# A change to a kernel

A Trainium2 kernel in raw Bass. Each change is traced through the code before it is run; then its result is given, and at the end why.

## The inputs

From the reference program:

~~~python
D_MODEL = 1024
BATCH = 1
SEQ = 512
DEPTH = 1
DEC_BATCH = 8
DEC_SEQ = 4
PAST_LEN = 4096
PAGE_SIZE = 128
MLA_HEADS = 8
QK_NOPE_DIM = 64
QK_ROPE_DIM = 32
V_HEAD_DIM = 64
Q_LORA_RANK = 384
KV_LORA_RANK = 256
KV_CACHE_DIM = KV_LORA_RANK + QK_ROPE_DIM
ROPE_THETA = 10000.0
MLA_SCALE = (QK_NOPE_DIM + QK_ROPE_DIM) ** -0.5
Q_BLOCK = 128
LRU_WIDTH = D_MODEL // 2
LRU_BLOCKS = 8
LRU_BLOCK_DIM = LRU_WIDTH // LRU_BLOCKS
LRU_C = 8.0
CONV_WIDTH = 4
MIX_OUT = MLA_HEADS * V_HEAD_DIM + LRU_WIDTH
IN_PROJ_DIM = Q_LORA_RANK + KV_LORA_RANK + QK_ROPE_DIM + 2 * LRU_WIDTH
IN_SPLITS = (Q_LORA_RANK, Q_LORA_RANK + KV_LORA_RANK, Q_LORA_RANK + KV_LORA_RANK + QK_ROPE_DIM,
             Q_LORA_RANK + KV_LORA_RANK + QK_ROPE_DIM + LRU_WIDTH)
N_MEM = 256
MEM_HEADS = 4
MEM_HEAD_DIM = D_MODEL // MEM_HEADS
D_FF = 4 * D_MODEL
EPS = 1e-6
F32 = jnp.float32
kernel_name = "hybrid_mla_rglru_memory_decode_step"
~~~

The reference program's inputs, by name, type and shape:

~~~text
x_prompt: float32 [1, 512, 1024]
x_sample: float32 [8, 4, 1024]
cache_mla: float32 [1, 320, 128, 288]
cache_mem_k: float32 [1, 8, 256, 4, 256]
cache_mem_v: float32 [1, 8, 256, 4, 256]
state_lru_h: float32 [1, 8, 512]
state_conv: float32 [1, 8, 3, 512]
page_table: int32 [8, 32]
mem_prompt: float32 [1, 256, 1024]
norm_mix_g: float32 [1, 1024]
w_in: float32 [1, 1024, 1696]
q_norm_g: float32 [1, 384]
w_q_up: float32 [1, 384, 768]
kv_norm_g: float32 [1, 256]
w_uk: float32 [1, 256, 8, 64]
w_uv: float32 [1, 256, 8, 64]
conv_w: float32 [1, 4, 512]
conv_b: float32 [1, 512]
lru_w_a: float32 [1, 8, 64, 64]
lru_b_a: float32 [1, 512]
lru_w_x: float32 [1, 8, 64, 64]
lru_b_x: float32 [1, 512]
lru_lambda: float32 [1, 512]
w_out: float32 [1, 1024, 1024]
norm_mem_g: float32 [1, 1024]
mem_norm_g: float32 [1, 1024]
w_mem_q: float32 [1, 1024, 1024]
w_mem_k: float32 [1, 1024, 1024]
w_mem_v: float32 [1, 1024, 1024]
w_mem_o: float32 [1, 1024, 1024]
norm_mlp_g: float32 [1, 1024]
w_up: float32 [1, 1024, 4096]
w_down: float32 [1, 4096, 1024]
final_norm_g: float32 [1024]
~~~

## The kernel

This version passes the check below. Parts that the changes do not touch are left out, as marked.

~~~python
import concourse.bass as bass
from concourse import mybir
from contextlib import ExitStack
# ... lines 4 to 9 stand in the diff
D, TP, BD, TD = 1024, 512, 8, 4
TS = BD * TD
T = TP + TS
HALF = T // 2
KD = D // 128
PAGES, PAGE, POOL = 32, 128, 320
H, DN, DR, DV = 8, 64, 32, 64
QR, CR = 384, 256
ROW = CR + DR
LW = 512
NW = LW // 128
# ... lines 21 to 24 left out
EPS = 1e-6
# ... lines 26 to 31 stand in the diff
for _name, _rows in (("norm_mix_g", 8), ("norm_mem_g", 8), ("mem_norm_g", 8), ("norm_mlp_g", 8), ("final_norm_g", 8),
# ... lines 33 to 38 left out
U_OUT, U_MQ, U_MO, U_MLP = 36, 44, 52, 60
T_IN, T_MK, T_MV, T_QU, T_UV, T_UK = 0, 14, 22, 30, 38, 42
T_OUT, T_MQ, T_MO, T_MLP = 46, 54, 62, 70
IN_COLS = [0, 128, 256, 384, 512, 576] + [QR + CR + DR + 128 * i for i in range(8)]
NORMS = [("XT", KD), ("c", 2), ("q", 3), ("XT", KD), ("XT", KD), ("XT", KD)]
NORM_BASE = [sum(k for _, k in NORMS[:i]) for i in range(len(NORMS))]
# ... lines 45 to 52 left out
def build(nc, x_prompt, x_sample, cache_mla, cache_mem_k, cache_mem_v, state_lru_h, state_conv, page_table,
# ... lines 54 to 59 left out
    ctx = ExitStack()
    with ctx:
        def sem(name):
            return ctx.enter_context(nc.semaphore(name))
        base = (nc.sbuf_base + 63) // 64 * 64
        top = [base]
        def at(name, shape, dt, offset):
            return nc.alloc_sbuf_tensor_at(name, shape, dt, offset=offset)
        def keep(name, shape, dt=F32):
            n = 4
            for s in shape[1:]:
                n *= s
            o = top[0]
            top[0] += (n + 31) // 32 * 32
            return at(name, shape, dt, o)
# ... lines 75 to 80 stand in the diff
        causal = keep("causal", [128, 128])
        newmask = keep("newmask", [TS, BD, 32])
        vec = keep("vec", [128, NVEC])
# ... lines 84 to 89 stand in the diff
        whi = keep("whi", [128, 2, 1024], F32R)
        wlo = keep("wlo", [128, 2, 1024], F32R)
        memKT = keep("memKT", [128, KD, M])
        memV = keep("memV", [128, 2, D])
        P0 = top[0]
        xs = at("xs", [128, 5, D], F32, P0)
        mT_hi = at("mT_hi", [128, KD, M], F32R, P0 + 20480)
        mT_lo = at("mT_lo", [128, KD, M], F32R, P0 + 20480 + 8192)
        xc = at("xc", [128, NW, T], F32, P0)
# ... lines 99 to 105 stand in the diff
        lxs = at("lxs", [128, NW, BD, 7], F32, M0 + 8256)
        gate = at("gate", [128, NW, T], F32, M0 + 9152)
# ... lines 108 to 110 left out
        cn = at("cn", [128, 2, T], F32, M0 + 37440)
        kr = at("kr", [128, T], F32, M0 + 41792)
        cn_hi = at("cn_hi", [128, 2, T], F32R, M0 + 43968)
        cn_lo = at("cn_lo", [128, 2, T], F32R, M0 + 48320)
        Q0 = M0 + 52672
# ... lines 116 to 122 left out
        R0 = Q0 + 17408
        knat = at("knat", [128, 2, 2, 128], F32, R0)
        vtr = at("vtr", [128, 2, M], F32, R0 + 2048)
# ... lines 126 to 132 stand in the diff
        nrs = [at(f"nrs{j}", [128, T], F32, o) for j, o in enumerate((M0, M0 + 8704, M0 + 8704))]
        ntb = [at(f"ntb{j}", [128, 2, T], F32, o) for j, o in enumerate((M0 + 2176, M0 + 10880, M0 + 10880))]
        Kb = at("Kb", [128, 4, TP], F32, M0)
        vn = at("vn", [128, 4, 512], F32, M0 + 8192)
# ... lines 137 to 157 stand in the diff
        mss = at("mss", [128, 8, 128], F32, M0 + 18432)
# ... lines 159 to 167 left out
        gps = ctx.enter_context(nc.psum_tensor("gps", [128, 4, 512], F32))
# ... lines 169 to 175 stand in the diff
        tile_free = [sem("tile_free0"), sem("tile_free1")]
        dve_step, act_step = sem("dve_step"), sem("act_step")
        small_set = sem("small_set")
        vec_T, vec_ok = sem("vec_T"), sem("vec_ok")
        xt_T, xt_a, xt_d = sem("xt_T"), sem("xt_a"), sem("xt_d")
        nm_sqa, nm_sqd, nm_used, nm_var, nm_rs, nm_t, nm_hi, nm_lo = (
# ... lines 182 to 187 left out
        gl_sq, gl_z, gl_e, gl_t, gl_hi, gl_lo = (sem(f"gelu_{s}") for s in ("sq", "z", "e", "t", "hi", "lo"))
        tail_ok, tail_T, tail_ev = sem("tail_ok"), sem("tail_T"), sem("tail_ev")
        sp_e, sp_1, sp_l, sp_ok = (sem(f"softplus_{s}") for s in ("e", "one", "ln", "ok"))
        q_raw, q_swap, q_ok = sem("q_raw"), sem("q_swap"), sem("q_ok")
        row_T, row_ev, row_out = sem("row_T"), sem("row_ev"), [sem("row_out0"), sem("row_out1"), sem("row_outs")]
        v_ok, k_rope, k_ok = sem("v_ok"), sem("k_rope"), sem("k_ok")
# ... lines 194 to 204 stand in the diff
            sem(f"ks_{s}") for s in ("T", "ea", "ed", "S", "max", "mT", "diag", "bc", "sub", "p", "sum", "den",
                                     "pv", "o", "hi", "lo"))
        qm_a = sem("qm_ok")
        res_ok = sem("res_ok")
        mlp_sq, mlp_hi, mlp_lo = sem("mlp_sq"), sem("mlp_hi"), sem("mlp_lo")
        y_T, y_a, y_d, y_out = sem("y_T"), sem("y_a"), sem("y_d"), [sem("y_out0"), sem("y_out1")]
# ... lines 211 to 220 left out
        wuk_v = w_uk[0].rearrange("(k p) h d -> p k (h d)", p=128)
# ... lines 222 to 227 stand in the diff
            for i in range(4):
                sp.dma_start(xs[:, i, :], x_prompt[0, 128 * i:128 * i + 128, :]).then_inc(x_in[i], 16)
                if i == 0:
                    for name, src in (("norm_mix_g", norm_mix_g[0]), ("norm_mem_g", norm_mem_g[0]),
# ... lines 232 to 236 left out
                        sp.dma_start(vecrow[o:o + n, :], src.rearrange("(a n) -> a n", n=128)).then_inc(vec_in, 16)
# ... lines 238 to 241 left out
            sp.dma_start(xs[0:TS, 4, :], x_sample.rearrange("b t n -> (b t) n")).then_inc(x_in[4], 16)
# ... lines 243 to 249 stand in the diff
                k = src.shape[1]
                sp.dma_start(wraw[:, u % 2, 0:n].rearrange("p (k n) -> p k n", k=k), src).then_inc(raw_in[u % 2], 16)
# ... lines 252 to 269 left out
            load_unit(U_UV, wuv_v, 1024)
# ... lines 271 to 299 stand in the diff
            for i in range(2, 8):
# ... lines 301 to 305 left out
            for n in range(2, 16):
# ... lines 307 to 309 left out
                src = cache_mem_k[0, n] if n < 8 else cache_mem_v[0, n - 8]
# ... lines 311 to 325 left out
            for i in range(5):
# ... lines 327 to 330 left out
                else:
                    sp.dma_start(y_sample.rearrange("b t n -> (b t) n"), yn[0:TS, 0, :]).then_inc(y_out[0], 16)
            sp.wait_ge(y_out[0], 48)
            sp.wait_ge(y_out[1], 32)
        @block.gpsimd
# ... lines 336 to 341 stand in the diff
                    pool.wait_ge(tile_done, used)
                pool.sem_inc(pool_go, 1)
                nc.gpsimd.tensor_scalar(whi[:, slot, 0:n], wraw[:, slot, 0:n], 1.0, 1.0, ALU.mult, ALU.mult
                                        ).then_inc(pool_step, 1)
# ... lines 346 to 368 stand in the diff
# ... lines 369 to 371 left out
        def _(pe):
# ... lines 373 to 540 left out
            for n in range(4 * H + 3):
# ... lines 542 to 561 left out
                if m >= 0 and m % 4 == 3:
# ... lines 563 to 567 left out
                    for kt in range(4):
# ... lines 569 to 575 stand in the diff
                    mm = nc.tensor.transpose(aux[0:64, g, 128 * i:128 * i + 128], wuk[:, c, 64 * h:64 * h + 64],
                                             ident[:, :])
                mm.then_inc(wk_T, 1)
            pe.wait_ge(wk_ev, 4)
            for h in range(H):
                for c in range(2):
                    mm = nc.tensor.matmul(gps[:, 0, (c * H + h) * TS:(c * H + h + 1) * TS],
                                          wukT[:, h, 128 * c:128 * c + 128], q[0:64, h, TP:T],
# ... lines 584 to 669 stand in the diff
                    mm = nc.tensor.matmul(aux[r:r + 64, 0, TS * (h // 2):TS * (h // 2) + TS],
# ... lines 671 to 673 left out
# ... lines 674 to 681 stand in the diff
# ... lines 682 to 792 left out
        def _(act):
            count = [0]
            def step(ins):
                count[0] += 1
                ins.then_inc(act_step, 1)
                act.wait_ge(act_step, count[0])
# ... lines 799 to 978 left out
            for n in range(4 * H + 3):
# ... lines 980 to 999 left out
                if m >= 0 and m % 8 == 7:
                    j = m // 8
                    act.wait_ge(at_pv, 2 * j + 2)
                    nc.scalar.copy(act_hi[:, j, 0:TP], gps[:, 3, :]).then_inc(at_hi, 1)
            act.wait_ge(at_lo, 4)
            for g in range(4):
# ... lines 1006 to 1036 stand in the diff
            def big_norm(j, bi, res, used):
# ... lines 1038 to 1105 left out
        def _(dve):
            count = [0]
            loop = [0]
            def step(ins):
                count[0] += 1
                ins.then_inc(dve_step, 1)
                dve.wait_ge(dve_step, loop[0] + count[0])
# ... lines 1113 to 1115 left out
            V.tensor_copy(st[:, :, :], aux[:, 3, 0:128].rearrange("p (w n) -> p w n", w=NW)).then_inc(vec_ok, 1)
            dve.wait_ge(vec_ok, 1)
            for i in range(5):
                n = 128 if i < 4 else TS
                dve.wait_ge(xt_T, 2 * i + 2)
# ... lines 1121 to 1126 stand in the diff
                    if n >= 2:
# ... lines 1128 to 1262 left out
            for n in range(4 * H + 3):
# ... lines 1264 to 1280 left out
                if m >= 0 and m % 8 == 7:
                    j = m // 8
                    dve.wait_ge(at_hi, j + 1)
# ... lines 1284 to 1296 stand in the diff
                                    gps[:, 0, c * 256:c * 256 + 256].rearrange("p (h b t) -> p h b t", h=H, t=TD))
# ... lines 1298 to 1398 stand in the diff
            def residual(t, k, done):
                dve.wait_ge(tile_done, t + 1)
                x = halves(XT[:, k, :])
                step(V.tensor_tensor(x, gps[:, 2 * (t % 2):2 * (t % 2) + 2, 0:HALF], x, ALU.add))
                dve.sem_inc(tile_free[t % 2], 1)
# ... lines 1404 to 1500 left out
            dve.sem_inc(res_ok, 1)
            big_norm(5, 2, "final_norm_g", False)
            for i in range(5):
                n = 128 if i < 4 else TS
                dve.wait_ge(y_T, 2 * i + 2)
# ... lines 1506 to 1512 stand in the diff
# ... lines 1513 to 1549 left out
~~~

## The check

Each version is built for the chip and then run in the instruction-level simulator with its race detector on. The run must end, and the outputs must be finite and agree with the reference within bounds. A version can fail by a data race, a semaphore race, a deadlock, NaN or inf, wrong values, a read of memory that it has not written, or a refusal by the build. The simulator fills memory that was never written with NaN and refuses most reads of bytes that still belong to an earlier tile.

## Change 1, to the kernel above

~~~diff
--- before.py
+++ after.py
@@ -4,6 +4,7 @@
 F32 = mybir.dt.float32
 F32R = mybir.dt.float32r
 I32 = mybir.dt.int32
+U32 = mybir.dt.uint32
 ALU = mybir.AluOpType
 ACT = mybir.ActivationFunctionType
 AX = mybir.AxisListType.X
@@ -26,6 +27,7 @@
 MLA_SCALE = float((DN + DR) ** -0.5)
 MEM_SCALE = float(MD ** -0.5)
 A_N = 4 * H
+NH = 2 * BD
 GELU_1 = 1.5957691216057308
 GELU_3 = GELU_1 * 0.044715
 VEC, _n = {}, 0
@@ -75,6 +77,7 @@
         XT = keep("XT", [128, KD, T])
         ident = keep("ident", [128, 128])
         ones = keep("ones", [128, 128])
+        COS0 = top[0]
         cosT = keep("cosT", [128, T])
         sinT = keep("sinT", [128, T])
         swap = keep("swap", [128, DR])
@@ -84,6 +87,9 @@
         st = keep("st", [128, NW, 32])
         nba = keep("nba", [128, 8])
         spl = keep("spl", [128, 2, NW])
+        ptw = keep("ptw", [128, 16], I32)
+        lane = keep("lane", [128, 1], I32)
+        idx = keep("idx", [128, 16], U32)
         act_hi = keep("act_hi", [128, KD, T], F32R)
         act_lo = keep("act_lo", [128, KD, T], F32R)
         wraw = keep("wraw", [128, 2, 1024])
@@ -99,7 +105,7 @@
         lt = at("lt", [128, 4, T], F32, P0 + 8704)
         rstd_qc = at("rstd_qc", [128, T], F32, P0 + 17408)
         tail = at("tail", [128, NW, 48], F32, P0 + 17408 + 2176)
-        pg = at("pg", [128, 2, 16, ROW], F32, P0)
+        pg = at("pg", [128, 3, 16, ROW], F32, P0)
         kc = at("kc", [128, 2, 2, D], F32, P0)
         M0 = P0 + 36864
         lx = at("lx", [128, NW, TP + 3], F32, M0)
@@ -126,7 +132,6 @@
         rowp = at("rowp", [128, 2, ROW], F32, R0)
         rows_s = at("rows_s", [TS, ROW], F32, R0 + 2304)
         assert R0 + 4096 <= nc.sbuf_usable_end, (R0 + 4096, nc.sbuf_usable_end)
-        ptb = cosT[0:1, 0:BD * PAGES].bitcast(I32)
         tnat = at("tnat", [48, LW], F32, M0 + 9152)
         ntq = at("ntq", [128, T], F32, M0 + 11200)
         nsq = [at(f"nsq{j}", [128, 4, T], F32, o) for j, o in enumerate((Q0 + 4096 - 1536, M0, M0))]
@@ -137,21 +142,33 @@
         pb = at("pb", [128, 2, 512], F32, M0 + 16384)
         pT = at("pT", [128, 2, 4, 512], F32, M0 + 20480)
         sm = at("sm", [128, 3, 32], F32, M0 + 36864)
-        ep = at("ep", [128, 2, 16, 32], F32, M0)
-        cT = at("cT", [128, 2, 1152], F32, M0 + 4096)
-        qlat = at("qlat", [128, 2, BD, 32], F32, M0 + 13312)
-        qrope = at("qrope", [128, BD, 32], F32, M0 + 15360)
-        latcur = at("latcur", [128, 2, 2, 32], F32, M0 + 16384)
-        ropecur = at("ropecur", [128, 2, 4, 32], F32, M0 + 16896)
-        ctxa = at("ctxa", [128, 2, BD, 32], F32, M0 + 17920)
-        wuv = at("wuv", [128, 2, 512], F32, M0 + 19968)
-        wuk = at("wuk", [128, 2, 512], F32, M0 + 24064)
-        wukT = at("wukT", [64, H, CR], F32, M0 + 28160)
-        ropc = at("ropc", [128, 2, 128], F32, M0 + 36352)
-        es = at("es", [128, 20, 32], F32, M0 + 43968)
-        krz = at("krz", [128, TS], F32, M0 + 43968 + 2560)
-        diag = at("diag", [32, 32], F32, M0 + 43968 + 2688)
-        gmx = at("gmx", [32, 2], F32, M0 + 43968 + 2816)
+        cT = at("cT", [128, 2, 2048], F32, M0 + 18432)
+        ropT = at("ropT", [128, 512], F32, M0 + 34816)
+        wuk = at("wuk", [128, 2, 512], F32, M0 + 18432)
+        wukT = at("wukT", [64, H, CR], F32, M0 + 22528)
+        pn = at("pn", [128, 2, 32], F32, M0 + 36864)
+        sl = at("sl", [128, 2, 2, BD], F32, M0 + 37120)
+        nm = at("nm", [128, 16], F32, M0 + 37248)
+        sn = at("sn", [128, 2, 2], F32, M0 + 37312)
+        nmn = at("nmn", [128, 2], F32, M0 + 37344)
+        pTs = at("pTs", [128, 512], F32, M0 + 37440)
+        ropc = at("ropc", [128, 4, 128], F32, M0 + 39488)
+        qrc = at("qrc", [128, BD * 32], F32, M0 + 30720)
+        ctxn = at("ctxn", [128, 512], F32, M0 + 41792)
+        qlat = at("qlat", [128, 2, BD, 32], F32, M0 + 43968)
+        qropez = at("qropez", [128, BD, 128], F32, M0 + 46016)
+        ps = [at("ps0", [128, 512], F32, M0 + 50112), at("ps1", [128, 512], F32, R0)]
+        pick = at("pick", [128, 32], F32, M0 + 52160)
+        wuv = at("wuv", [128, 2, 512], F32, COS0)
+        ctxh = at("ctxh", [128, NH, CR], F32, Q0)
+        pnT = at("pnT", [32, 256], F32, Q0 + 16384)
+        ml = at("ml", [32, 2, 9, BD], F32, M0 + 18432)
+        wt = at("wt", [32, 9, BD], F32, M0 + 19072)
+        mx = at("mx", [32, BD], F32, M0 + 19456)
+        wq = at("wq", [128, 18], F32, M0 + 19520)
+        wd = at("wd", [128, 16, 32], F32, M0 + 19648)
+        fin = at("fin", [128, 2, CR], F32, M0 + 21760)
+        ctxa = at("ctxa", [128, 2, BD, 32], F32, M0 + 23808)
         mp = at("mp", [128, 2, M], F32, M0)
         mpT = at("mpT", [128, 2, 2, 512], F32, M0 + 2048)
         kcT = at("kcT", [128, 4, 4, 128], F32, M0 + 10240)
@@ -169,7 +186,7 @@
         aux = ctx.enter_context(nc.psum_tensor("aux", [128, 4, 512], F32))
         const_in, vec_in, state_in, lruw_in = sem("const_in"), sem("vec_in"), sem("state_in"), sem("lruw_in")
         x_in = [sem(f"x_in{i}") for i in range(5)]
-        mem_in, wabs_in, pt_in = sem("mem_in"), sem("wabs_in"), sem("pt_in")
+        mem_in, wabs_in, pt_in = sem("mem_in"), [sem("wabs_in0"), sem("wabs_in1")], sem("pt_in")
         raw_in = [sem(f"raw_in{i}") for i in range(2)]
         w_ready, pool_step, pool_go = sem("w_ready"), sem("pool_step"), sem("pool_go")
         tile_done = sem("tile_done")
@@ -194,11 +211,14 @@
         at_s, at_nm, at_exp, at_p, at_T, at_pT, at_pv, at_hi, at_lo = (
             sem(f"at_{s}") for s in ("s", "nm", "exp", "p", "T", "pT", "pv", "hi", "lo"))
         wk_T, wk_ev, ql_ps, ql_ok = sem("wk_T"), sem("wk_ev"), sem("ql_ps"), sem("ql_ok")
-        page_in = [[sem(f"page_in{h}{j}") for j in range(4)] for h in range(2)]
-        e_cur, e_T, e_ta, e_td, e_S, e_max, e_mT, e_diag, e_bc, e_sub, e_p, e_sum, e_ctx, e_comb, e_x, e_f = (
-            sem(f"e_{s}") for s in ("cur", "T", "ta", "td", "S", "max", "mT", "diag", "bc", "sub", "p", "sum",
-                                    "ctx", "comb", "x", "f"))
-        e_rc = sem("e_rc")
+        page_in = [sem(f"page_in{r}") for r in range(3)]
+        new_row = sem("new_row")
+        ropc_ok = sem("ropc_ok")
+        lane_ok, idx_ok = sem("lane_ok"), sem("idx_ok")
+        new_pe, new_dve, new_act = sem("new_pe"), sem("new_dve"), sem("new_act")
+        g_T, g_ta, g_td, g_S, g_max, g_exp, g_PT, g_pe, g_V, g_cb = (
+            sem(f"g_{s}") for s in ("T", "ta", "td", "S", "max", "exp", "PT", "pe", "V", "cb"))
+        fold_pe, fold_dve, fold_act = sem("fold_pe"), sem("fold_dve"), sem("fold_act")
         so_ps, so_hi, so_lo = sem("so_ps"), sem("so_hi"), sem("so_lo")
         kc_in = [sem(f"kc_in{i}") for i in range(2)]
         ks_T, ks_ea, ks_ed, ks_S, ks_max, ks_mT, ks_diag, ks_bc, ks_sub, ks_p, ks_sum, ks_den, ks_pv, ks_o, ks_hi, ks_lo = (
@@ -222,6 +242,7 @@
         wuv_v = w_uv[0].rearrange("(k p) h d -> p k (h d)", p=128)
         wout_v, wmq_v, wmo_v, wup_v = kp(w_out[0]), kp(w_mem_q[0]), kp(w_mem_o[0]), kp(w_up[0])
         wdn_v = w_down[0].rearrange("(g k p) n -> g p k n", p=128, k=KD)
+        rows_of_pages = cache_mla[0].rearrange("a (e k) n -> (a e) (k n)", e=8)
         @block.sync
         def _(sp):
             sp.dma_start(ident[:, :], t_ident).then_inc(const_in, 16)
@@ -243,7 +264,9 @@
             for t, src in ((cosT[64:96, :], t_cos), (sinT[64:96, :], t_sin), (swap[64:96, :], t_swap),
                            (causal[:, :], t_causal), (newmask[:, :, :], t_new)):
                 sp.dma_start(t, src).then_inc(const_in, 16)
-            sp.dma_start(ptb[0:1, :], page_table.rearrange("(a b) n -> a (b n)", a=1)).then_inc(pt_in, 16)
+            for e in range(8):
+                sp.dma_start(ptw[16 * e:16 * e + 16, :], page_table.rearrange("b (h p) -> p (b h)", p=16),
+                             allow_slow_non_contiguous=True).then_inc(pt_in, 16)
             def load_unit(u, src, n):
                 if u >= 2:
                     sp.wait_ge(w_ready, u - 1)
@@ -271,29 +294,11 @@
             load_unit(U_UK, wuk_v, 1024)
             for i in range(2):
                 load_unit(U_OUT + i, wout_v[:, :, 128 * i:128 * i + 128], 1024)
-            sp.wait_ge(nm_lo, NORM_BASE[3])
-            sp.wait_ge(gl_lo, NW)
-            sp.wait_ge(tail_T, 1)
-            sp.wait_ge(tile_done, T_QU)
-            sp.wait_ge(pt_in, 16)
-            def load_pages(b, half):
-                for j in range(4):
-                    for i in range(4):
-                        at_ = b * PAGES + (16 * half + 4 * j + i)
-                        r = sp.value_load(ptb[0:1, bass.ds(at_, 1)], min_val=0, max_val=POOL - 1)
-                        sp.dma_start(pg[:, half, 4 * j + i, :],
-                                     cache_mla[0, bass.ds(r, 1), :, :].rearrange("a p n -> (a p) n")
-                                     ).then_inc(page_in[half][j], 16)
-            for half in range(2):
-                load_pages(0, half)
             sp.wait_ge(at_lo, 4)
-            sp.dma_start(wuk[:, :, :], wuk_v).then_inc(wabs_in, 16)
-            sp.dma_start(wuv[:, :, :], wuv_v).then_inc(wabs_in, 16)
-            with sp.Fori(1, BD) as b:
-                for half in range(2):
-                    sp.wait_ge(e_ctx, 2 * b + half - 1)
-                    load_pages(b, half)
-            sp.wait_ge(e_ctx, 2 * BD)
+            sp.dma_start(wuk[:, :, :], wuk_v).then_inc(wabs_in[0], 16)
+            sp.wait_ge(q_ok, H)
+            sp.dma_start(wuv[:, :, :], wuv_v).then_inc(wabs_in[1], 16)
+            sp.wait_ge(g_V, NH)
             for b in range(2):
                 sp.dma_start(kc[:, b % 2, :, :], cache_mem_k[0, b].rearrange("(m p) h d -> p m (h d)", p=128)
                              ).then_inc(kc_in[b % 2], 16)
@@ -336,6 +341,7 @@
         def _(pool):
             nc.gpsimd.memset(ones[:, :], 1.0).then_inc(small_set, 1)
             nc.gpsimd.memset(lw[:, :, :, :], 0.0).then_inc(lw_zero, 1)
+            nc.gpsimd.iota(lane[:, :], [[0, 1]], channel_multiplier=1).then_inc(lane_ok, 1)
             def split(slot, n, k, first_raw, used):
                 pool.wait_ge(raw_in[slot], first_raw)
                 if used is not None:
@@ -346,23 +352,39 @@
                 pool.wait_ge(pool_step, k)
                 nc.gpsimd.tensor_tensor(wlo[:, slot, 0:n], wraw[:, slot, 0:n], whi[:, slot, 0:n].bitcast(F32),
                                         ALU.subtract).then_inc(w_ready, 1)
-            def rope_parts(b, first):
-                for half in range(2):
-                    for j in range(4):
-                        pool.wait_ge(page_in[half][j], 64 * b + 64)
-                        if not (first and half == 0 and j < 2):
-                            pool.wait_ge(e_T, 8 * b + (4 * half + j - 1))
-                        pool.sem_inc(pool_go, 1)
-                        nc.gpsimd.tensor_scalar(ropc[:, j % 2, :].rearrange("p (i r) -> p i r", i=4),
-                                                pg[:, half, 4 * j:4 * j + 4, CR:ROW], 1.0, 1.0, ALU.mult, ALU.mult
-                                                ).then_inc(e_rc, 1)
+            def gather(n):
+                nc.gpsimd.indirect_dma_start(
+                    pg[:, n % 3, :, :].rearrange("p k d -> p (k d)"), None, rows_of_pages,
+                    bass.IndirectOffsetOnAxis(ap=idx[:, n:n + 1], axis=0)).then_inc(page_in[n % 3], 16)
+            def rope_part(n):
+                pool.wait_ge(page_in[n % 3], 16 * (n // 3) + 16)
+                if n == 0:
+                    pool.wait_ge(new_pe, 1)
+                else:
+                    pool.wait_ge(g_T, 9 * n - 8)
+                nc.gpsimd.tensor_scalar(ropc[:, :, :].rearrange("p i (j r) -> p j i r", j=4),
+                                        pg[:, n % 3, :, CR:ROW].rearrange("p (j i) r -> p j i r", j=4), 1.0, 1.0,
+                                        ALU.mult, ALU.mult).then_inc(ropc_ok, 1)
             for u in range(U_MLP):
                 n = 576 if U_QU <= u < U_UV else 1024
+                if u == U_OUT:
+                    pool.wait_ge(idx_ok, 1)
+                    pool.wait_ge(nm_lo, NORM_BASE[3])
+                    pool.wait_ge(gl_lo, NW)
+                    pool.wait_ge(tail_T, 1)
+                    pool.wait_ge(tile_done, T_QU)
+                    gather(0)
+                    gather(1)
                 if u == U_OUT + 2:
                     pool.wait_ge(at_lo, 4)
-                    rope_parts(0, True)
-                    with pool.Fori(1, BD) as b:
-                        rope_parts(b, False)
+                    gather(2)
+                    rope_part(0)
+                    rope_part(1)
+                    for i in range(2, NH):
+                        rope_part(i)
+                        if i + 1 < NH:
+                            pool.wait_ge(g_V, i - 1)
+                            gather(i + 1)
                 split(u % 2, n, u + 1, 16 * (u // 2 + 1), last_tile(u - 2) + 1 if u >= 2 else None)
             with pool.Fori(0, 8 * GROUPS) as m:
                 for s in range(2):
@@ -569,7 +591,7 @@
                         mm = nc.tensor.matmul(O_BANK[r:r + 64, 128 * kt:TP], vn[:, kt, 64 * h:64 * h + 64],
                                               pT[:, h % 2, kt, 128 * kt:TP], start=(kt == 0), stop=(kt == 3))
                     mm.then_inc(at_pv, 1)
-            pe.wait_ge(wabs_in, 32)
+            pe.wait_ge(wabs_in[0], 16)
             for g in range(4):
                 for i in range(4):
                     h, c = 2 * g + i // 2, i % 2
@@ -584,86 +606,123 @@
                                           start=True, stop=True)
             mm.then_inc(ql_ps, 1)
             pe.wait_ge(ql_ok, 1)
-            TA, TB = (gps[:, 0, :], gps[:, 2, :]), (gps[:, 1, :], gps[:, 3, :])
-            TR, SB, CB, MB = aux[:, 0, 0:128], aux[:, 1, :], aux[:, 2, :], aux[:, 3, :]
-            def turn_and_score(b, half, first):
-                n = 2 * b + half
-                def score(j):
-                    pe.wait_ge(e_ta, 4 * n + (j + 1))
-                    pe.wait_ge(e_td, 8 * n + (2 * j + 2))
-                    if j == 0:
-                        pe.wait_ge(e_cur, n + 1)
-                        if not (first and half == 0):
-                            pe.wait_ge(e_sub, n)
-                    r = j % 2
-                    nc.tensor.matmul(SB[:, 128 * j:128 * j + 128], cT[:, r, 1024:1152],
-                                     ropecur[:, half, :, :].rearrange("p i q -> p (i q)"), start=True, stop=True)
-                    for i in range(4):
-                        for c in range(2):
-                            o = 128 * j + 32 * i
-                            mm = nc.tensor.matmul(SB[:, o:o + 32], cT[:, r, 512 * c + 128 * i:512 * c + 128 * i + 128],
-                                                  latcur[:, half, c, :], start=False, stop=True, skip_group_check=True)
-                    return mm
+            pe.wait_ge(wk_ev, 4)
+            for g in range(2):
+                out = aux[:, 0, 32 * g:32 * g + 32]
+                for c in range(2):
+                    nc.tensor.matmul(out, qlat[:, c, 4 * g:4 * g + 4, :].rearrange("p b q -> p (b q)"), cn[:, c, TP:T],
+                                     start=(c == 0), stop=False)
+                nc.tensor.matmul(out, qrc[64:96, 128 * g:128 * g + 128], kr[64:96, TP:T], start=False, stop=False
+                                 ).then_inc(new_row, 1)
+                pe.wait_ge(new_row, 2 * g + 1)
+                mm = nc.tensor.matmul(out, newmask[0:TS, 4 * g:4 * g + 4, :].rearrange("p b q -> p (b q)"),
+                                      ident[0:TS, 0:TS], start=False, stop=True)
+                if g == 0:
+                    mm.then_inc(new_row, 1)
+                    pe.wait_ge(new_row, 2)
+            mm.then_inc(new_pe, 1)
+            def turn(n):
+                pe.wait_ge(page_in[n % 3], 16 * (n // 3) + 16)
+                pe.wait_ge(ropc_ok, n + 1)
+                for i in range(9):
+                    k = 9 * n + i
+                    if k >= 4:
+                        pe.wait_ge((g_ta, g_td)[k % 2], (k - 2) // 2 if k % 2 == 0 else (k - 3) // 2)
+                    for z in range(4):
+                        if i == 0:
+                            src = ropc[:, z, :]
+                        else:
+                            c, j = divmod(i - 1, 4)
+                            src = pg[:, n % 3, 4 * j + z, 128 * c:128 * c + 128]
+                        mm = nc.tensor.transpose(gps[:, k % 4, 128 * z:128 * z + 128], src, ident[:, :])
+                    mm.then_inc(g_T, 1)
+            def score(n):
+                b = n // 2
+                out = aux[:, 1 + n % 2, :]
+                if n >= 2:
+                    pe.wait_ge(g_exp, n - 1)
+                k = 9 * n
+                pe.wait_ge((g_ta, g_td)[k % 2], k // 2 + 1)
+                nc.tensor.matmul(out, qropez[:, b, :], ropT[:, :], start=True, stop=False, skip_group_check=True)
+                for c in range(2):
+                    for j in range(4):
+                        k = 9 * n + 1 + 4 * c + j
+                        pe.wait_ge((g_ta, g_td)[k % 2], k // 2 + 1)
+                        mm = nc.tensor.matmul(out[32 * j:32 * j + 32, :], qlat[:, c, b, :],
+                                              cT[:, c, 512 * j:512 * j + 512], start=False, stop=(c == 1),
+                                              skip_group_check=True)
+                mm.then_inc(g_S, 1)
+            def turn_p(n):
+                pe.wait_ge(g_exp, n + 1)
+                if n:
+                    pe.wait_ge(g_pe, n)
+                for i in range(4):
+                    mm = nc.tensor.transpose(aux[:, 0, 128 * i:128 * i + 128], ps[n % 2][:, 128 * i:128 * i + 128],
+                                             ident[:, :])
+                mm.then_inc(g_PT, 1)
+            def values(n):
+                pe.wait_ge(g_pe, n + 1)
+                if n >= 1:
+                    pe.wait_ge(g_cb, n)
+                for i in range(4):
+                    for j in range(4):
+                        mm = nc.tensor.matmul(aux[32 * j:32 * j + 32, 3, 0:256],
+                                              pTs[:, 128 * i + 32 * j:128 * i + 32 * j + 32],
+                                              pg[:, n % 3, 4 * j + i, 0:CR], start=(i == 0), stop=(i == 3),
+                                              skip_group_check=True)
+                mm.then_inc(g_V, 1)
+            turn(0)
+            pe.wait_ge(new_act, 2)
+            for g in range(2):
+                mm = nc.tensor.transpose(aux[0:32, 3, 128 * g:128 * g + 128], pn[:, g, :], ident[:, :])
+            mm.then_inc(new_pe, 1)
+            score(0)
+            pe.wait_ge(new_dve, 2)
+            for g in range(2):
+                mm = nc.tensor.matmul(aux[:, 2, 256 * g:256 * g + 256], pnT[:, 128 * g:128 * g + 128], rows_s[:, 0:CR],
+                                      start=True, stop=True)
+            mm.then_inc(new_pe, 1)
+            pe.wait_ge(new_dve, 3)
+            for n in range(NH - 1):
+                turn(n + 1)
+                turn_p(n)
+                score(n + 1)
+                values(n)
+            turn_p(NH - 1)
+            for j in range(4):
+                nc.tensor.matmul(aux[0:32, 1, 32 * j:32 * j + 32], ident[:, 32 * j:32 * j + 32],
+                                 sl[:, :, :, :].rearrange("p m h b -> p (m h b)"), start=True, stop=True)
+            for j in range(4):
+                mm = nc.tensor.matmul(aux[0:32, 1, 128 + 4 * j:132 + 4 * j], ident[:, 32 * j:32 * j + 32],
+                                      sn[:, :, :].rearrange("p m g -> p (m g)"), start=True, stop=True)
+            mm.then_inc(fold_pe, 1)
+            values(NH - 1)
+            pe.wait_ge(fold_dve, 2)
+            pe.wait_ge(g_cb, NH)
+            for j in range(4):
+                nc.tensor.matmul(aux[32 * j:32 * j + 32, 3, 0:16], ident[0:32, 0:32],
+                                 wt[:, 2 * j:2 * j + 2, :].rearrange("p a b -> p (a b)"), start=True, stop=True)
+            for j in range(4):
+                mm = nc.tensor.matmul(aux[32 * j:32 * j + 32, 3, 16:18], ident[0:32, 0:32],
+                                      wt[:, 8, :].rearrange("p (g b) -> p g b", g=2)[:, :, j], start=True, stop=True)
+            mm.then_inc(fold_pe, 1)
+            pe.wait_ge(fold_dve, 3)
+            for g in range(2):
                 for j in range(4):
-                    r = j % 2
-                    pe.wait_ge(page_in[half][j], 64 * b + 64)
-                    if not (first and half == 0 and j < 2):
-                        pe.wait_ge(e_ta, 4 * n + (j - 1))
-                        pe.wait_ge(e_td, 8 * n + (2 * j - 2))
-                    for c in range(2):
-                        for i in range(4):
-                            nc.tensor.transpose((TA, TB)[c][r][:, 128 * i:128 * i + 128],
-                                                pg[:, half, 4 * j + i, 128 * c:128 * c + 128], ident[:, :])
-                    if not (first and half == 0 and j == 0):
-                        pe.wait_ge(e_td, 8 * n + 2 * j)
-                    pe.wait_ge(e_rc, 4 * n + (j + 1))
-                    nc.tensor.transpose(TR, ropc[:, r, :], ident[:, :]).then_inc(e_T, 1)
-                    if j:
-                        score(j - 1)
-                mm = score(3)
-                if half == 1:
-                    for c in range(2):
-                        nc.tensor.matmul(MB[0:TS, 256:288], cn[:, c, TP:T], latcur[:, half, c, :],
-                                         start=(c == 0), stop=False)
-                    mm = nc.tensor.matmul(MB[0:TS, 256:288], krz[:, :], ropecur[:, half, 2, :],
-                                          start=False, stop=True)
-                mm.then_inc(e_S, 1)
-            def maximum(b, half):
-                n = 2 * b + half
-                pe.wait_ge(e_max, n + 1)
-                nc.tensor.transpose(MB[0:32, 0:128], es[:, half, :], ident[:, :]).then_inc(e_mT, 1)
-                pe.wait_ge(e_diag, n + 1)
-                nc.tensor.matmul(MB[:, 128:160], ones[0:32, :], diag[:, :], start=True, stop=True
-                                 ).then_inc(e_bc, 1)
-            def values(b, half, first):
-                n = 2 * b + half
-                pe.wait_ge(e_p, n + 1)
-                if not (first and half == 0):
-                    pe.wait_ge(e_comb, n)
+                    for half in range(2):
+                        b = 4 * g + j
+                        mm = nc.tensor.matmul(aux[32 * j:32 * j + 32, 2 - g, 0:256], wd[:, 8 * half + b, :],
+                                              ctxh[:, 2 * b + half, :], start=(half == 0), stop=(half == 1),
+                                              skip_group_check=True)
+                mm.then_inc(fold_pe, 1)
+            for g in range(2):
+                pe.wait_ge(fold_dve, g + 4)
                 for c in range(2):
-                    for i in range(16):
-                        nc.tensor.matmul(CB[:, 32 * c:32 * c + 32], pg[:, half, i, 128 * c:128 * c + 128],
-                                         ep[:, half, i, :], start=(i == 0), stop=(half == 0 and i == 15))
-                    if half == 1:
-                        nc.tensor.matmul(CB[:, 32 * c:32 * c + 32], rows_s[:, 128 * c:128 * c + 128],
-                                         es[0:TS, 4, :], start=False, stop=True)
-                pe.wait_ge(e_sum, n + 1)
-                nc.tensor.matmul(CB[:, 64:96], ones[:, :], es[:, 5 + half, :], start=True, stop=True
-                                 ).then_inc(e_ctx, 1)
-            turn_and_score(0, 0, True)
-            maximum(0, 0)
-            turn_and_score(0, 1, True)
-            values(0, 0, True)
-            maximum(0, 1)
-            with pe.Fori(1, BD) as b:
-                turn_and_score(b, 0, False)
-                values(b - 1, 1, False)
-                maximum(b, 0)
-                turn_and_score(b, 1, False)
-                values(b, 0, False)
-                maximum(b, 1)
-            values(BD - 1, 1, False)
-            pe.wait_ge(e_comb, 2 * BD)
+                    mm = nc.tensor.transpose(gps[:, 0, 256 * c + 128 * g:256 * c + 128 * g + 128],
+                                             fin[:, g, 128 * c:128 * c + 128], ident[:, :])
+            mm.then_inc(fold_pe, 1)
+            pe.wait_ge(wabs_in[1], 16)
+            pe.wait_ge(fold_dve, 6)
             for h in range(H):
                 for c in range(2):
                     r = 64 * (h % 2)
@@ -674,8 +733,8 @@
             pe.wait_ge(gl_lo, NW)
             pe.wait_ge(at_lo, 4)
             pe.wait_ge(so_lo, 1)
-            pe.wait_ge(e_td, 16 * 2 * 4)
-            pe.wait_ge(e_ta, 16 * 4)
+            pe.wait_ge(g_td, 9 * NH // 2)
+            pe.wait_ge(g_ta, 9 * NH // 2)
             for i in range(8):
                 act_tile(U_OUT + i, T_OUT + i)
             sq8 = lambda j: (lambda n: nsq[j][:, 2 * (n % 2) + (n // 2) % 2, :])
@@ -1006,31 +1065,36 @@
                 act.wait_ge(wk_T, g + 1)
                 nc.scalar.copy(wukT[:, 2 * g:2 * g + 2, :],
                                aux[0:64, g, :].rearrange("p (h n) -> p h n", h=2)).then_inc(wk_ev, 1)
-            def e_half(b, half, first):
-                n = 2 * b + half
-                for j in range(4):
-                    act.wait_ge(e_T, 4 * n + (j + 1))
-                    nc.scalar.copy(cT[:, j % 2, 0:512], gps[:, 2 * (j % 2), :]).then_inc(e_ta, 1)
-            def e_exp(b, half):
-                n = 2 * b + half
-                act.wait_ge(e_sub, n + 1)
-                if half == 1:
-                    nc.scalar.activation(es[0:TS, 4, :], es[0:TS, 3, :], ACT.Exp, scale=MLA_SCALE).then_inc(e_x, 1)
-                nc.scalar.activation(ep[:, half, :, :], ep[:, half, :, :], ACT.Exp, scale=MLA_SCALE).then_inc(e_p, 1)
-            def e_factors(b):
-                act.wait_ge(e_f, b + 1)
-                nc.scalar.activation(es[:, 12:14, :], es[:, 10:12, :], ACT.Exp, scale=MLA_SCALE).then_inc(e_x, 1)
-            e_half(0, 0, True)
-            e_exp(0, 0)
-            e_half(0, 1, True)
-            e_exp(0, 1)
-            with act.Fori(1, BD) as b:
-                e_half(b, 0, False)
-                e_exp(b, 0)
-                e_factors(b - 1)
-                e_half(b, 1, False)
-                e_exp(b, 1)
-            e_factors(BD - 1)
+            act.wait_ge(new_dve, 1)
+            for g in range(2):
+                nc.scalar.activation(pn[:, g, :], aux[:, 0, 32 * g:32 * g + 32], ACT.Exp, bias=nmn[:, g:g + 1],
+                                     scale=MLA_SCALE, accum_out=sn[:, 1, g:g + 1]).then_inc(new_act, 1)
+            def turned(n):
+                for i in range(9):
+                    k = 9 * n + i
+                    if k % 2 == 0:
+                        act.wait_ge(g_T, k + 1)
+                        dst = ropT[:, :] if i == 0 else cT[:, (i - 1) // 4, 512 * ((i - 1) % 4):512 * ((i - 1) % 4) + 512]
+                        nc.scalar.copy(dst, gps[:, k % 4, :]).then_inc(g_ta, 1)
+            def keep_ctx(n):
+                act.wait_ge(g_V, n + 1)
+                nc.scalar.copy(ctxh[:, n, :], aux[:, 3, 0:256]).then_inc(g_cb, 1)
+            turned(0)
+            act.wait_ge(row_out[0], 32)
+            act.wait_ge(row_out[1], 32)
+            for n in range(NH):
+                act.wait_ge(g_max, n + 1)
+                if n >= 2:
+                    act.wait_ge(g_PT, n - 1)
+                nc.scalar.activation(ps[n % 2][:, :], aux[:, 1 + n % 2, :], ACT.Exp, bias=nm[:, n:n + 1],
+                                     scale=MLA_SCALE, accum_out=sl[:, 1, n % 2, n // 2:n // 2 + 1]).then_inc(g_exp, 1)
+                if n >= 1:
+                    keep_ctx(n - 1)
+                if n < NH - 1:
+                    turned(n + 1)
+            act.wait_ge(fold_dve, 1)
+            nc.scalar.activation(wt[:, :, :], wt[:, :, :], ACT.Exp, scale=MLA_SCALE).then_inc(fold_act, 1)
+            keep_ctx(NH - 1)
             act.wait_ge(so_ps, 1)
             nc.scalar.copy(act_hi[:, 0:4, TP:T], aux[:, 0, 0:4 * TS].rearrange("p (k n) -> p k n", k=4)
                            ).then_inc(so_hi, 1)
@@ -1121,6 +1185,10 @@
                 V.tensor_copy(XT[:, 4:8, 128 * i:128 * i + n],
                               aux[:, 2 * (i % 2) + 1, :].rearrange("p (k n) -> p k n", k=4)[:, :, 0:n]
                               ).then_inc(xt_d, 1)
+            dve.wait_ge(lane_ok, 1)
+            step(V.tensor_scalar(lane[:, :], lane[:, :], 4, None, ALU.logical_shift_right))
+            dve.wait_ge(pt_in, 128)
+            V.tensor_scalar(idx[:, :], ptw[:, :], 8.0, lane[:, 0:1], ALU.mult, ALU.add).then_inc(idx_ok, 1)
             dve.wait_ge(xt_d, 5)
             def norm_squares(buf, base):
                 for n in range(4):
@@ -1284,13 +1352,13 @@
                     V.tensor_tensor(act_lo[:, j, 0:TP], gps[:, 3, :], act_hi[:, j, 0:TP].bitcast(F32), ALU.subtract
                                     ).then_inc(at_lo, 1)
             dve.wait_ge(at_lo, 4)
+            step(V.memset(qropez[:, :, :], 0.0))
             for r in range(4):
-                step(V.tensor_copy(qrope[32 * r:32 * r + 32, :, :].rearrange("p b (h t) -> p h b t", t=TD),
+                step(V.tensor_copy(qropez[32 * r:32 * r + 32, :, 32 * r:32 * r + 32].rearrange("p b (h t) -> p h b t", t=TD),
                                    q[R, :, TP:T].rearrange("p h (b t) -> p h b t", t=TD)))
-            step(V.memset(krz[:, :], 0.0))
-            step(V.tensor_copy(krz[R, :], kr[R, TP:T]))
-            step(V.memset(ropecur[:, :, :, :], 0.0))
-            step(V.memset(es[:, 0:7, :], 0.0))
+            step(V.tensor_copy(qrc[R, :].rearrange("p (b h t) -> p h b t", b=BD, t=TD),
+                               q[R, :, TP:T].rearrange("p h (b t) -> p h b t", t=TD)))
+            step(V.tensor_reduce(pick[:, :], ident[:, :].rearrange("p (j q) -> p q j", j=4), AX, ALU.add))
             dve.wait_ge(ql_ps, 1)
             for c in range(2):
                 ins = V.tensor_copy(qlat[:, c, :, :].rearrange("p b (h t) -> p h b t", t=TD),
@@ -1298,101 +1366,56 @@
                 if c == 0:
                     step(ins)
             ins.then_inc(ql_ok, 1)
-            dve.wait_ge(ql_ok, 1)
-            SB, CB, MB = aux[:, 1, :], aux[:, 2, :], aux[:, 3, :]
-            def e_half(b, half, first):
-                n = 2 * b + half
-                if not first:
-                    dve.wait_ge(e_S, n - 1)
-                step(V.tensor_scalar(latcur[:, half, :, :], qlat[:, :, bass.ds(b, 1), :]
-                                     .rearrange("p c a q -> p (c a) q"), 1.0, None, ALU.mult))
-                for r in range(4):
-                    ins = V.tensor_scalar(ropecur[32 * r:32 * r + 32, half, r, :],
-                                          qrope[32 * r:32 * r + 32, bass.ds(b, 1), :].rearrange("p a q -> p (a q)"),
-                                          1.0, None, ALU.mult)
-                    if r < 3:
-                        step(ins)
-                ins.then_inc(e_cur, 1)
-                for j in range(4):
-                    dve.wait_ge(e_T, 4 * n + (j + 1))
-                    V.tensor_copy(cT[:, j % 2, 512:1024], gps[:, 2 * (j % 2) + 1, :]).then_inc(e_td, 1)
-                    V.tensor_copy(cT[:, j % 2, 1024:1152], aux[:, 0, 0:128]).then_inc(e_td, 1)
-            def e_maximum(b, half):
-                n = 2 * b + half
-                dve.wait_ge(e_S, n + 1)
-                ins = V.tensor_reduce(es[:, half, :], SB.rearrange("p (i q) -> p q i", q=32), AX, ALU.max)
-                if half == 1:
-                    step(ins)
-                    step(V.tensor_tensor(es[0:TS, 2, :], MB[0:TS, 256:288],
-                                         newmask[:, bass.ds(b, 1), :].rearrange("p a q -> p (a q)"), ALU.add))
-                    ins = V.tensor_tensor(es[0:TS, 1, :], es[0:TS, 1, :], es[0:TS, 2, :], ALU.max)
-                ins.then_inc(e_max, 1)
-                dve.wait_ge(e_mT, n + 1)
-                step(V.tensor_reduce(gmx[:, 0:1], MB[0:32, 0:128], AX, ALU.max))
-                V.tensor_scalar(diag[:, :], ident[0:32, 0:32], gmx[:, 0:1], None, ALU.mult).then_inc(e_diag, 1)
-                dve.wait_ge(e_bc, n + 1)
-                step(V.tensor_copy(es[:, 8 + half, :], MB[:, 128:160]))
-                if half == 1:
-                    step(V.tensor_tensor(es[0:TS, 3, :], es[0:TS, 2, :], es[0:TS, 9, :], ALU.subtract))
-                V.tensor_tensor(ep[:, half, :, :], SB.rearrange("p (i q) -> p i q", q=32),
-                                es[:, 8 + half, :].unsqueeze(1).to_broadcast([128, 16, 32]), ALU.subtract
-                                ).then_inc(e_sub, 1)
-            def e_sums(b, half):
-                n = 2 * b + half
-                dve.wait_ge(e_p, n + 1)
-                ins = V.tensor_reduce(es[:, 5 + half, :], ep[:, half, :, :].rearrange("p i q -> p q i"), AX, ALU.add)
-                if half == 1:
-                    step(ins)
-                    ins = V.tensor_tensor(es[0:TS, 6, :], es[0:TS, 6, :], es[0:TS, 4, :], ALU.add)
-                ins.then_inc(e_sum, 1)
-            def e_keep(b):
-                dve.wait_ge(e_ctx, 2 * b + 1)
-                step(V.tensor_copy(es[:, 16:18, :], CB[:, 0:64].rearrange("p (c q) -> p c q", c=2)))
-                step(V.tensor_copy(es[:, 14, :], es[:, 8, :]))
-                V.tensor_copy(es[:, 15, :], CB[:, 64:96]).then_inc(e_comb, 1)
-            def e_combine(b):
-                dve.wait_ge(e_comb, 2 * b + 1)
-                dve.wait_ge(e_ctx, 2 * b + 2)
-                step(V.tensor_tensor(es[:, 18, :], es[:, 14, :], es[:, 9, :], ALU.max))
-                step(V.tensor_tensor(es[:, 10, :], es[:, 14, :], es[:, 18, :], ALU.subtract))
-                V.tensor_tensor(es[:, 11, :], es[:, 9, :], es[:, 18, :], ALU.subtract).then_inc(e_f, 1)
-                dve.wait_ge(e_x, 2 * b + 2)
-                step(V.tensor_tensor(es[:, 7, :], es[:, 15, :], es[:, 12, :], ALU.mult))
-                step(V.tensor_tensor(es[:, 19, :], CB[:, 64:96], es[:, 13, :], ALU.mult))
-                step(V.tensor_tensor(es[:, 7, :], es[:, 7, :], es[:, 19, :], ALU.add))
-                step(V.reciprocal(es[:, 7, :], es[:, 7, :]))
-                for f in (12, 13):
-                    step(V.tensor_tensor(es[:, f, :], es[:, f, :], es[:, 7, :], ALU.mult))
-                for c in range(2):
-                    step(V.tensor_tensor(es[:, 16 + c, :], es[:, 16 + c, :], es[:, 12, :], ALU.mult))
-                    step(V.tensor_tensor(es[:, 19, :], CB[:, 32 * c:32 * c + 32], es[:, 13, :], ALU.mult))
-                    ins = V.tensor_tensor(ctxa[:, c, bass.ds(b, 1), :].rearrange("p a q -> p (a q)"),
-                                          es[:, 16 + c, :], es[:, 19, :], ALU.add)
-                    if c == 0:
-                        step(ins)
-                ins.then_inc(e_comb, 1)
-            e_half(0, 0, True)
-            e_maximum(0, 0)
-            e_half(0, 1, True)
-            e_sums(0, 0)
-            e_maximum(0, 1)
-            e_keep(0)
-            count0 = count[0]
-            with dve.Fori(1, BD) as b:
-                loop[0] = b * LOOP_STEPS - LOOP_STEPS
-                e_half(b, 0, False)
-                e_sums(b - 1, 1)
-                e_maximum(b, 0)
-                e_combine(b - 1)
-                e_half(b, 1, False)
-                e_sums(b, 0)
-                e_maximum(b, 1)
-                e_keep(b)
-            assert count[0] - count0 == LOOP_STEPS, count[0] - count0
-            loop[0] = 0
-            count[0] = count0 + (BD - 1) * LOOP_STEPS
-            e_sums(BD - 1, 1)
-            e_combine(BD - 1)
+            dve.wait_ge(new_pe, 1)
+            step(V.tensor_reduce(sn[:, 0, :], aux[:, 0, 0:64].rearrange("p (g k) -> p g k", g=2), AX, ALU.max))
+            V.tensor_scalar(nmn[:, :], sn[:, 0, :], -MLA_SCALE, None, ALU.mult).then_inc(new_dve, 1)
+            def turned(n):
+                for i in range(9):
+                    k = 9 * n + i
+                    if k % 2:
+                        dve.wait_ge(g_T, k + 1)
+                        dst = ropT[:, :] if i == 0 else cT[:, (i - 1) // 4, 512 * ((i - 1) % 4):512 * ((i - 1) % 4) + 512]
+                        V.tensor_copy(dst, gps[:, k % 4, :]).then_inc(g_td, 1)
+            turned(0)
+            dve.wait_ge(new_pe, 2)
+            V.tensor_copy(pnT[:, :], aux[0:32, 3, 0:256]).then_inc(new_dve, 1)
+            dve.wait_ge(new_pe, 3)
+            V.tensor_copy(ctxn[:, :], aux[:, 2, :]).then_inc(new_dve, 1)
+            for n in range(NH):
+                dve.wait_ge(g_S, n + 1)
+                step(V.tensor_reduce(sl[:, 0, n % 2, n // 2:n // 2 + 1], aux[:, 1 + n % 2, :], AX, ALU.max))
+                V.tensor_scalar(nm[:, n:n + 1], sl[:, 0, n % 2, n // 2:n // 2 + 1], -MLA_SCALE, None, ALU.mult
+                                ).then_inc(g_max, 1)
+                if n < NH - 1:
+                    turned(n + 1)
+                dve.wait_ge(g_PT, n + 1)
+                if n >= 1:
+                    dve.wait_ge(g_V, n)
+                V.tensor_copy(pTs[:, :], aux[:, 0, :]).then_inc(g_pe, 1)
+            dve.wait_ge(fold_pe, 1)
+            step(V.tensor_copy(ml[:, :, 0:8, :].rearrange("p m a b -> p m (a b)").rearrange("p m (j n) -> p j m n", j=4),
+                               aux[0:32, 1, 0:128].rearrange("p (j m n) -> p j m n", j=4, m=2)))
+            step(V.tensor_copy(ml[:, :, 8, :].rearrange("p m (g b) -> p m g b", g=2),
+                               aux[0:32, 1, 128:144].rearrange("p (b m g) -> p m g b", b=4, m=2)))
+            step(V.tensor_reduce(mx[:, :], ml[:, 0, :, :].rearrange("p a b -> p b a"), AX, ALU.max))
+            V.tensor_tensor(wt[:, :, :], ml[:, 0, :, :], mx[:, :].unsqueeze(1).to_broadcast([32, 9, BD]), ALU.subtract
+                            ).then_inc(fold_dve, 1)
+            dve.wait_ge(fold_act, 1)
+            step(V.tensor_tensor(ml[:, 0, :, :], wt[:, :, :], ml[:, 1, :, :], ALU.mult))
+            step(V.tensor_reduce(mx[:, :], ml[:, 0, :, :].rearrange("p a b -> p b a"), AX, ALU.add))
+            step(V.reciprocal(mx[:, :], mx[:, :]))
+            V.tensor_tensor(wt[:, :, :], wt[:, :, :], mx[:, :].unsqueeze(1).to_broadcast([32, 9, BD]), ALU.mult
+                            ).then_inc(fold_dve, 1)
+            dve.wait_ge(fold_pe, 2)
+            step(V.tensor_copy(wq[:, :], aux[:, 3, 0:18]))
+            V.tensor_tensor(wd[:, :, :], pick[:, :].unsqueeze(1).to_broadcast([128, 16, 32]),
+                            wq[:, 0:16].unsqueeze(2).to_broadcast([128, 16, 32]), ALU.mult).then_inc(fold_dve, 1)
+            for g in range(2):
+                dve.wait_ge(fold_pe, g + 3)
+                V.scalar_tensor_tensor(out=fin[:, g, :], in0=ctxn[:, 256 * g:256 * g + 256], scalar=wq[:, 16 + g:17 + g],
+                                       in1=aux[:, 2 - g, 0:256], op0=ALU.mult, op1=ALU.add).then_inc(fold_dve, 1)
+            dve.wait_ge(fold_pe, 5)
+            V.tensor_copy(ctxa[:, :, :, :].rearrange("p c b q -> p (c b q)"), gps[:, 0, :]).then_inc(fold_dve, 1)
             dve.wait_ge(so_hi, 1)
             V.tensor_tensor(act_lo[:, 0:4, TP:T], aux[:, 0, 0:4 * TS].rearrange("p (k n) -> p k n", k=4),
                             act_hi[:, 0:4, TP:T].bitcast(F32), ALU.subtract).then_inc(so_lo, 1)
@@ -1506,7 +1529,6 @@
                 if i >= 2:
                     dve.wait_ge(y_out[i % 2], 16 * (i // 2))
                 V.tensor_copy(yn[0:n, i % 2, 512:1024], aux[0:n, 2 * (i % 2) + 1, :]).then_inc(y_d, 1)
-LOOP_STEPS = 31
 _INS = ["x_prompt", "x_sample", "cache_mla", "cache_mem_k", "cache_mem_v", "state_lru_h", "state_conv", "page_table",
         "mem_prompt", "norm_mix_g", "w_in", "q_norm_g", "w_q_up", "kv_norm_g", "w_uk", "w_uv", "conv_w", "conv_b",
         "lru_w_a", "lru_b_a", "lru_w_x", "lru_b_x", "lru_lambda", "w_out", "norm_mem_g", "mem_norm_g",
~~~

### Trace

1. The hunks, in order.
 - Constants and persistents: `U32`, `NH = 16`, `COS0`, and new `ptw`, `lane`, `idx`.
 - Layout: `pg` grows to 3 slots; `ptb` goes; the decode buffers are re-laid in M0, Q0, R0 and at `COS0`.
 - Semaphores: `wabs_in` splits in two, `page_in` becomes three, and `new_*`, `g_*`, `fold_*` replace `e_*`.
 - sync: 8 `ptw` DMAs; page loads go; `wuv` loads after `q_ok`; `kc` waits `g_V`.
 - gpsimd: `iota`, `gather`, `rope_part`.
 - tensor, scalar, vector: a new unrolled 16-half-batch decode and a fold; `LOOP_STEPS` goes.

2. Space. Growth is 64 + 32 + 64 = 160 bytes. The persistents before `vec` sum to 24448. `NVEC` is partly left out; 77 columns is an estimate from the input names, giving 320. Then `st`, `nba`, `spl` take 576, the new three 160, `act_hi`/`act_lo` 34816, and `wraw`, `whi`, `wlo`, `memKT`, `memV` 40960. P0 is base + 101280. Adding 36864 + 52672 + 17408 + 4096 gives base + 212320, against about 212992 usable. It fits if the base, counted above the DMA scratch, is at most about 670; the base is not printed, so a small risk remains.

3. Overlaps. `pg` takes 3·18432 = 55296, ending at M0+18432, where `cT` starts. `cT` ends at 34816, `ropT` at 36864, `pn` at 37120, `sl` at 37248, `nm` at 37312, `sn` at 37328, and `nmn` starts at 37344. `pTs` ends at 39488, `ropc` at 41536, `ctxn` at 43840, `qlat` at 46016, `qropez` at 50112, `ps0` at 52160, `pick` at 52288, below 52672. `ctxh` plus `pnT` fill exactly 17408. `ps1` ends at R0+2048, below `rows_s` at 2304. `wuv` uses 4096 of the 4352 bytes of `cosT` and `sinT`.

4. Indices. `ptw[16e+p, 2b+h]` is page 16h+p of batch b. `lane` is shifted right by 4, giving e, and `step` waits before it is read as a scalar. Eight DMAs give `pt_in` 128, the full count. Row `page*8+e` of `rows_of_pages` has 16 tokens of 288 values, one slot row. Maximum 319·8+7 = 2559, in bounds. An int32 pointer scalar is legal by the Trainium skill's page on DVE scalar operands, and values below 2^24 are exact.

5. Can slots 0 and 1 be filled too early? The gathers wait for `idx_ok`, `nm_lo` 13, `gl_lo`, `tail_T` and `tile_done` 30, the removed sync guards. These waits precede split 36, whose weights serve only `U_OUT`, so they block no earlier tile. `gather(2)` waits `at_lo` 4, hence `at_pv` 8, after all reads of `Kb`, `vn`, `pb`, `pT`.

6. Slot reuse. For i=2, `g_V` 1 precedes `gather(3)` into slot 0. For i=14, `g_V` 13 is `values(12)`, and `gather(15)` uses slot 0, last owned by 12. Each `page_in` has one gather in flight and is waited at its full count.

7. Can `ropc` be overwritten while in use? `rope_part(0)` waits `new_pe` 1, after `cn` was read. `rope_part(3)` waits `g_T` 19, which is turn 2's first group, the one reading `ropc`. Closed. `turn(n+1)` needs that part, which needs only `turn(n)` and older `values`; no cycle.

8. New rows. Both latent matmuls use 128 rows, then `qrc[64:96]` uses row tile 64, then the mask row tile 0, all in aux bank 0. The PSUM page warns that different row tiles collide in one bank. `new_row` is 1 then 2 for g=0, and for g=1 the wait is 3, met by its own matmul. Every change between small row tiles is waited. The second group's `start` clears bits only, and the first is finished. The mask values are left out; an infinite mask would give NaN through `ident`, but nothing printed shows one.

9. Turns. Nine groups a half-batch, 144 in all. k=4 waits `g_ta` 1, k=5 waits `g_td` 1, k=143 waits `g_td` 70, the copy of 139. That guards each gps bank. The final totals are 72 and 72, as waited.

10. Does a `cT` copy for n+1 overtake `score(n)`? ACT has waited `g_max` n+1 and DVE `g_S` n+1. For n=0, `cT` covers `wuk`, `wukT` and `qrc`; `g_T` comes after their matmuls, which the TensorE page says complete in program order. Closed.

11. Scores. `ropc[:, z, 32j+r]` transposes to rows 32j+r, so `qropez` yields rows 32j+q for token 4j+z. Latent matmuls add the same token to each quadrant. The first matmul with `start` covers all quadrants. Bank 1+n%2 is rewritten after `g_exp` n-1, the exp of n-2. Bank 2 at n=1 follows `new_dve` 3, and bank 1 at n=0 follows `wk_ev` 4.

12. Exp and values. `ps[n%2]` waits `g_PT` n-1. `ps1` first follows both `row_out` at 32, releasing `rowp`. `pTs` waits `g_V` n; bank 0 waits `g_pe` n; bank 3 waits `g_cb` n. In `values`, each quadrant has its own `start` at i=0, and the clear is per bank × quadrant. Token 4j+i matches column block 128i+32j.

13. Cycle hunt at n=7. `turn(8)` needs copies; ACT does `exp(7)` after `g_PT` 6, then `keep_ctx(6)` after `g_V` 7, all from earlier PE work. DVE copies before waiting `g_PT` 8. At the end, `keep_ctx(15)` follows `fold_dve` 1, which follows `fold_pe` 1, issued before `values(15)`. `values(15)` needs `g_cb` 15 only. No cycle.

14. Fold reads. `sl` and `sn` are fully written: 16 maxima, 16 sums, two new of each. Bank 1 is free after `g_exp` 16. `ml[m, 2j+h, b]` receives `(j m (h b))`, and slot 8 receives `(b m g)` for batch 4g+b. `mx` is a common maximum; the exp factors times sums give the denominator. `ml`, `wt`, `wd` and `fin` overlay `cT` after `g_S` 16.

15. Fold outputs. `wq[32j+q, 8h+b]` weights `ctxh[:, 2b+h]`; `pick` sums the four quadrants. `wq[:, 16+g]` matches `ctxn` rows for batch 4g+j. The `fold_pe` increments are 1, 2, 3, 4, 5; DVE waits 3 and 4 for banks 2 and 1, then 5. `fold_dve` is 4, 5, then 6. `fin` has one PSUM operand. gps bank 0 was drained within `score(15)`. `ctxa` columns come out as c, b, q, as the surviving head matmuls expect.

16. Late loads and leftovers. `wuv` overwrites the rope tables after `at_lo` 4 and `q_ok` H, and PE waits `wabs_in[1]`. The exact meaning of `q_ok` is in left-out lines. `kc` lands after `g_V` 16. Whether unseen lines still name `SB`, `CB` or `MB` cannot be told.

17. Weighing. No ordering, index or count fault follows from the printed lines. The riskiest new access is the third `pg` slot with its reuse, closed by `pool.wait_ge(g_V, i - 1)` before `gather(i + 1)`. The narrow space sum and the unseen builder rules on integer scalars are the residual risks. A pass is forecast.

Verdict before the run: it passes the check (chance of passing: 80 in 100).

### Result

The version passed the check. It also gave the right result on a Trainium2 chip.

## Why change 1 passed

A near version failed with a data race:

~~~text
RaceCondition: Single-core race (core 0)
WRITE(ps1_133) without proper synchronization with prior op READ(rowp_99) that updates row_out0 to 32, but this WRITE only waited on row_out0 >= 16. The prior op is SDMA packets on HWDGE queue of Activation (qActDynamicHW) engines 0,1,2,3,4,5,6,7,8,9,10,11,12,13,14,15 (#22 on engine 0).
Prior Instruction I-7654 : ACT DMACopy wait:S[row_ev]>=3 out=[dt.float32@out_2_dram_set+73728:[[288, 128], [1, 288]]] in=[dt.float32@rowp_99_set:[[576, 128], [1, 288]]] queue=qActDynamicHW mode=Copy oob_is_err=True cce_op=AluOpType.bypass single_packet=False ant_dge_precooked=True  update:S[row_out0]+=16
[cut]
~~~

From that version to this one (the hunks that bear on the fault; 5 others are left out):

~~~diff
--- before.py
+++ after.py
@@ -1079,6 +1079,8 @@
             def keep_ctx(n):
                 act.wait_ge(g_V, n + 1)
-                nc.scalar.copy(ctxh[:, n, :], aux[:, 3, 256 * (n % 2):256 * (n % 2) + 256]).then_inc(g_cb, 1)
+                nc.scalar.copy(ctxh[:, n, :], aux[:, 3, 0:256]).then_inc(g_cb, 1)
             turned(0)
+            act.wait_ge(row_out[0], 32)
+            act.wait_ge(row_out[1], 32)
             for n in range(NH):
                 act.wait_ge(g_max, n + 1)
~~~

`ps1` is placed at `R0`, the address of `rowp`. Its 2048 bytes cover all 1152 bytes of `rowp` slot 0 and 896 bytes of slot 1. `rowp` is still the source of output DMAs that ACT issued.

The near version's message names this pair: a WRITE of `ps1_133` against a READ of `rowp_99`. The reader is I-7654, which waited `row_ev` >= 3 and writes from element 73728 = 256·288, the third block of 128 rows. It takes `row_out0` to 32, while the write was covered only to 16. The writer is likely the exp for n = 1, the first to use `ps[1]`.

The rule comes from the DMA page and the message. A DMA has finished only at its full completion count, and issue order on ACT's own queue does not order it. A count of 16 covers slot 0's first DMA, not its second.

`act.wait_ge(row_out[0], 32)` stands before the exp loop and closes that pair. `act.wait_ge(row_out[1], 32)` does the same for slot 1, which the message does not name. `rows_s` starts at `R0 + 2304`, beyond `ps1`.

No run isolates these two lines, since other lines differ too. The passing version is reported correct on the chip; the near version on a chip is not run.

The trace in hindsight. The forecast was right. Step 12 decided the near version's risk: `ps1` "first follows both `row_out` at 32, releasing `rowp`". Step 17 instead ranked the third `pg` slot as riskiest; its guard does hold.

Step 13 is false in "`values(15)` needs `g_cb` 15 only": `pe.wait_ge(g_pe, n + 1)` also asks for `g_pe` 16. DVE raises that after `g_PT` 16 and `g_V` 15, both from earlier PE work, so there is still no cycle.

Step 2 rested on a guessed `NVEC` and an unprinted base; the pass settles that it fits. Steps 8 and 16 left open the mask values, `q_ok` and possible uses of `SB`, `CB` or `MB`; the pass settles that none of them breaks this check.

To carry over. When a re-laid buffer takes the address of a DMA's source, check that its first writer waits for the full count of the last DMA reading each overlapped slot, even if the same engine issued those DMAs.
